# Rework of the prompt sliding-window attention pipeline: softmax normalisation folded into the probability transposes, a third score buffer, and a new instruction order on three engines

A Trainium2 kernel in raw Bass, reviewed for correctness before it was run.

## The reference

~~~python
import jax, jax.numpy as jnp
from jax import lax
import numpy as np
D_MODEL = 1024
BATCH = 1
SEQ = 1024
DEPTH = 2
DEC_BATCH = 8
DEC_SEQ = 1
PAST_LEN = 1024
PAGE_SIZE = 128
HEAD_DIM = 64
N_A_HEADS = 8
A_WIDTH = N_A_HEADS * HEAD_DIM
N_Q_HEADS = 8
N_KV_HEADS = 2
GQA_GROUP = N_Q_HEADS // N_KV_HEADS
B_WIDTH = N_Q_HEADS * HEAD_DIM
KV_WIDTH = N_KV_HEADS * HEAD_DIM
MIX_WIDTH = A_WIDTH + B_WIDTH
DECAY_LORA = 64
AAA_LORA = 64
GATE_LORA = 160
A_PROJ = 3 * A_WIDTH + DECAY_LORA + AAA_LORA + GATE_LORA
B_PROJ = B_WIDTH + 2 * KV_WIDTH
IN_PROJ = A_PROJ + B_PROJ
WINDOW = 128
BLOCK = WINDOW
WIN_BUF = min(WINDOW, PAST_LEN)
D_FF = -(-8 * D_MODEL // (3 * 256)) * 256
ROPE_THETA = 10000.0
NORM_EPS = 1e-5
LNX_EPS = 64e-5
ATTN_SCALE = HEAD_DIM ** -0.5
kernel_name = "hybrid_rwkv7_swa_sink_decoder_step"
F32 = jnp.float32
def rmsnorm(x, g):
    xf = x.astype(F32)
    y = xf * lax.rsqrt(jnp.mean(xf * xf, axis=-1, keepdims=True) + NORM_EPS)
    return (y * g.astype(F32)).astype(x.dtype)
def rope(x, positions):
    half = HEAD_DIM // 2
    inv = ROPE_THETA ** (-jnp.arange(half, dtype=F32) / half)
    ang = positions.astype(F32)[:, None] * inv[None, :]
    cos = jnp.cos(ang)[:, None, :]
    sin = jnp.sin(ang)[:, None, :]
    xf = x.astype(F32)
    x1, x2 = xf[..., :half], xf[..., half:]
    return jnp.concatenate([x1 * cos - x2 * sin, x2 * cos + x1 * sin], axis=-1).astype(x.dtype)
def sink_softmax(s, mask, sink):
    s = jnp.where(mask, s, -jnp.inf)
    m = jnp.maximum(jnp.max(s, axis=-1, keepdims=True), sink)
    p = jnp.exp(s - m)
    return p / (jnp.sum(p, axis=-1, keepdims=True) + jnp.exp(sink - m))
def rwkv7_scan(r, decay, k, v, a_, b_, S0):
    def step(S, inp):
        r_t, w_t, k_t, v_t, a_t, b_t = inp
        sa = jnp.einsum('bhij,bhj->bhi', S, a_t)
        S = S * w_t[:, :, None, :] + sa[..., None] * b_t[:, :, None, :] + v_t[..., None] * k_t[:, :, None, :]
        y = jnp.einsum('bhij,bhj->bhi', S, r_t)
        return S, y
    seq = tuple(jnp.swapaxes(t, 0, 1) for t in (r, decay, k, v, a_, b_))
    S, y = lax.scan(step, S0, seq)
    return jnp.swapaxes(y, 0, 1), S
def rwkv7_mix(pa, shift_prev, S0, W, l):
    Bn, T, _ = pa.shape
    prev = jnp.concatenate([shift_prev[:, None].astype(pa.dtype), pa[:, :-1]], axis=1)
    xs = pa + W['mu'][l] * (prev - pa)
    r, k, v, wlo, alo, glo = jnp.split(
        xs, [A_WIDTH, 2 * A_WIDTH, 3 * A_WIDTH, 3 * A_WIDTH + DECAY_LORA, 3 * A_WIDTH + DECAY_LORA + AAA_LORA], axis=-1)
    w = -jax.nn.softplus(-(W['w0'][l] + jnp.tanh(wlo) @ W['w_decay_up'][l]).astype(F32)) - 0.5
    decay = jnp.exp(-jnp.exp(w))
    a = jax.nn.sigmoid((W['a0'][l] + alo @ W['w_a_up'][l]).astype(F32))
    g = jax.nn.sigmoid(glo) @ W['w_g_up'][l]
    hs = lambda t: t.reshape(Bn, T, N_A_HEADS, HEAD_DIM)
    kk = hs((k * W['k_k'][l]).astype(F32))
    kk = kk / jnp.maximum(jnp.sqrt(jnp.sum(kk * kk, axis=-1, keepdims=True)), 1e-12)
    k_mod = k.astype(F32) * (1.0 + (a - 1.0) * W['k_a'][l].astype(F32))
    rh, kh, vh, ah, dh = hs(r.astype(F32)), hs(k_mod), hs(v.astype(F32)), hs(a), hs(decay)
    y, S = rwkv7_scan(rh, dh, kh, vh, -kk, kk * ah, S0.astype(F32))
    mean = jnp.mean(y, axis=-1, keepdims=True)
    var = jnp.mean(jnp.square(y - mean), axis=-1, keepdims=True)
    yn = ((y - mean) * lax.rsqrt(var + LNX_EPS)).reshape(Bn, T, A_WIDTH)
    yn = yn * W['lnx_g'][l].astype(F32) + W['lnx_b'][l].astype(F32)
    bonus = (jnp.sum(rh * kh * W['r_k'][l].astype(F32), axis=-1, keepdims=True) * vh).reshape(Bn, T, A_WIDTH)
    out = (yn + bonus) * g.astype(F32)
    return out.astype(pa.dtype), pa[:, -1], S
def swa_banded(q, k, v, sink):
    Bn, T = q.shape[0], q.shape[1]
    nb = T // BLOCK
    qb = q.reshape(Bn, nb, BLOCK, N_KV_HEADS, GQA_GROUP, HEAD_DIM)
    def band(t):
        tb = t.reshape(Bn, nb, BLOCK, N_KV_HEADS, HEAD_DIM)
        prev = jnp.concatenate([jnp.zeros_like(tb[:, :1]), tb[:, :-1]], axis=1)
        return jnp.concatenate([prev, tb], axis=2)
    kb, vb = band(k), band(v)
    s = jnp.einsum('bnqkgd,bnskd->bnkgqs', qb, kb).astype(F32) * ATTN_SCALE
    i = jnp.arange(BLOCK)
    j = jnp.arange(2 * BLOCK)
    n = jnp.arange(nb)
    diff = i[:, None] - j[None, :] + BLOCK
    kpos = n[:, None] * BLOCK - BLOCK + j[None, :]
    mask = ((diff >= 0) & (diff < WINDOW))[None] & (kpos >= 0)[:, None, :]
    mask = mask[None, :, None, None]
    p = sink_softmax(s, mask, sink[None, None, :, :, None, None])
    o = jnp.einsum('bnkgqs,bnskd->bnqkgd', p.astype(vb.dtype), vb)
    return o.reshape(Bn, T, B_WIDTH)
def swa_step(q, k, v, kbuf, vbuf, sink, positions):
    Bn, T = q.shape[0], q.shape[1]
    kc = jnp.concatenate([kbuf.astype(k.dtype), k], axis=1)
    vc = jnp.concatenate([vbuf.astype(v.dtype), v], axis=1)
    qg = q.reshape(Bn, T, N_KV_HEADS, GQA_GROUP, HEAD_DIM)
    s = jnp.einsum('btkgd,bskd->bkgts', qg, kc).astype(F32) * ATTN_SCALE
    kpos = positions[0] - WIN_BUF + jnp.arange(WIN_BUF + T)
    diff = positions[:, None] - kpos[None, :]
    mask = ((diff >= 0) & (diff < WINDOW))[None, None, None]
    p = sink_softmax(s, mask, sink[None, :, :, None, None])
    o = jnp.einsum('bkgts,bskd->btkgd', p.astype(vc.dtype), vc).reshape(Bn, T, B_WIDTH)
    return o, kc[:, -WIN_BUF:], vc[:, -WIN_BUF:]
def decoder_layer(x, l, positions, shift_prev, S0, kbuf, vbuf, W):
    Bn, T, _ = x.shape
    h = rmsnorm(x, W['attn_norm'][l])
    proj = h @ W['w_in'][l]
    pa, pb = proj[..., :A_PROJ], proj[..., A_PROJ:]
    ya, new_shift, S_new = rwkv7_mix(pa, shift_prev, S0, W, l)
    q = pb[..., :B_WIDTH].reshape(Bn, T, N_Q_HEADS, HEAD_DIM)
    k = pb[..., B_WIDTH:B_WIDTH + KV_WIDTH].reshape(Bn, T, N_KV_HEADS, HEAD_DIM)
    v = pb[..., B_WIDTH + KV_WIDTH:].reshape(Bn, T, N_KV_HEADS, HEAD_DIM)
    q = rope(q, positions)
    k = rope(k, positions)
    sink = W['sinks'][l].reshape(N_KV_HEADS, GQA_GROUP).astype(F32)
    if kbuf is None:
        yb = swa_banded(q, k, v, sink)
        new_k, new_v = k[:, T - WIN_BUF:], v[:, T - WIN_BUF:]
    else:
        yb, new_k, new_v = swa_step(q, k, v, kbuf, vbuf, sink, positions)
    mixed = jnp.concatenate([ya, yb.astype(ya.dtype)], axis=-1) @ W['w_out'][l]
    x = x + mixed
    h2 = rmsnorm(x, W['ffn_norm'][l])
    x = x + (jax.nn.silu(h2 @ W['w_gate'][l]) * (h2 @ W['w_up'][l])) @ W['w_down'][l]
    return x, new_shift, S_new, new_k, new_v
def setup_inputs(seed: int = 0) -> dict:
    key = jax.random.key(seed)
    ks = iter(jax.random.split(key, 32))
    nrm = lambda shape, scale: scale * jax.random.normal(next(ks), shape, F32)
    x_prompt = nrm((BATCH, SEQ, D_MODEL), 1.0)
    x_sample = nrm((DEC_BATCH, DEC_SEQ, D_MODEL), 1.0)
    state_rwkv = nrm((DEPTH, DEC_BATCH, N_A_HEADS, HEAD_DIM, HEAD_DIM), 0.2)
    state_shift = nrm((DEPTH, DEC_BATCH, A_PROJ), 1.0)
    cache_k_win = nrm((DEPTH, DEC_BATCH, WIN_BUF, N_KV_HEADS, HEAD_DIM), 1.0)
    cache_v_win = nrm((DEPTH, DEC_BATCH, WIN_BUF, N_KV_HEADS, HEAD_DIM), 1.0)
    attn_norm = 1.0 + nrm((DEPTH, D_MODEL), 0.02)
    w_in = nrm((DEPTH, D_MODEL, IN_PROJ), D_MODEL ** -0.5)
    mu = jax.random.uniform(next(ks), (DEPTH, A_PROJ), F32)
    w0 = jax.random.uniform(next(ks), (DEPTH, A_WIDTH), F32, -6.0, -0.5)
    w_decay_up = nrm((DEPTH, DECAY_LORA, A_WIDTH), 0.1 * DECAY_LORA ** -0.5)
    a0 = nrm((DEPTH, A_WIDTH), 0.1)
    w_a_up = nrm((DEPTH, AAA_LORA, A_WIDTH), 0.5 * AAA_LORA ** -0.5)
    w_g_up = nrm((DEPTH, GATE_LORA, A_WIDTH), GATE_LORA ** -0.5)
    k_k = 0.85 + nrm((DEPTH, A_WIDTH), 0.05)
    k_a = 1.0 + nrm((DEPTH, A_WIDTH), 0.05)
    r_k = nrm((DEPTH, N_A_HEADS, HEAD_DIM), 0.1)
    lnx_g = 1.0 + nrm((DEPTH, A_WIDTH), 0.02)
    lnx_b = nrm((DEPTH, A_WIDTH), 0.02)
    sinks = nrm((DEPTH, N_Q_HEADS), 0.5)
    w_out = nrm((DEPTH, MIX_WIDTH, D_MODEL), MIX_WIDTH ** -0.5)
    ffn_norm = 1.0 + nrm((DEPTH, D_MODEL), 0.02)
    w_gate = nrm((DEPTH, D_MODEL, D_FF), D_MODEL ** -0.5)
    w_up = nrm((DEPTH, D_MODEL, D_FF), D_MODEL ** -0.5)
    w_down = nrm((DEPTH, D_FF, D_MODEL), D_FF ** -0.5)
    final_norm = 1.0 + nrm((D_MODEL,), 0.02)
    return {"x_prompt": x_prompt, "x_sample": x_sample, "state_rwkv": state_rwkv, "state_shift": state_shift,
            "cache_k_win": cache_k_win, "cache_v_win": cache_v_win, "attn_norm": attn_norm, "w_in": w_in,
            "mu": mu, "w0": w0, "w_decay_up": w_decay_up, "a0": a0, "w_a_up": w_a_up, "w_g_up": w_g_up,
            "k_k": k_k, "k_a": k_a, "r_k": r_k, "lnx_g": lnx_g, "lnx_b": lnx_b, "sinks": sinks,
            "w_out": w_out, "ffn_norm": ffn_norm, "w_gate": w_gate, "w_up": w_up, "w_down": w_down,
            "final_norm": final_norm}
def reference(x_prompt, x_sample, state_rwkv, state_shift, cache_k_win, cache_v_win, attn_norm, w_in, mu, w0,
              w_decay_up, a0, w_a_up, w_g_up, k_k, k_a, r_k, lnx_g, lnx_b, sinks, w_out, ffn_norm, w_gate, w_up,
              w_down, final_norm):
    W = dict(attn_norm=attn_norm, w_in=w_in, mu=mu, w0=w0, w_decay_up=w_decay_up, a0=a0, w_a_up=w_a_up,
             w_g_up=w_g_up, k_k=k_k, k_a=k_a, r_k=r_k, lnx_g=lnx_g, lnx_b=lnx_b, sinks=sinks, w_out=w_out,
             ffn_norm=ffn_norm, w_gate=w_gate, w_up=w_up, w_down=w_down)
    Bp, Tp = x_prompt.shape[0], x_prompt.shape[1]
    Ts = x_sample.shape[1]
    pos_p = jnp.arange(Tp, dtype=jnp.int32)
    pos_s = PAST_LEN + jnp.arange(Ts, dtype=jnp.int32)
    xp, xs = x_prompt, x_sample
    p_S, p_sh, p_k, p_v = [], [], [], []
    s_S, s_sh, s_k, s_v = [], [], [], []
    for l in range(DEPTH):
        shift0 = jnp.zeros((Bp, A_PROJ), xp.dtype)
        S0 = jnp.zeros((Bp, N_A_HEADS, HEAD_DIM, HEAD_DIM), F32)
        xp, sh, S, kw, vw = decoder_layer(xp, l, pos_p, shift0, S0, None, None, W)
        p_S.append(S); p_sh.append(sh); p_k.append(kw); p_v.append(vw)
        xs, sh, S, kw, vw = decoder_layer(xs, l, pos_s, state_shift[l], state_rwkv[l], cache_k_win[l],
                                          cache_v_win[l], W)
        s_S.append(S); s_sh.append(sh); s_k.append(kw); s_v.append(vw)
    y_prompt = rmsnorm(xp, final_norm)
    y_sample = rmsnorm(xs, final_norm)
    return (y_prompt, y_sample, jnp.stack(p_S), jnp.stack(p_sh), jnp.stack(p_k), jnp.stack(p_v),
            jnp.stack(s_S), jnp.stack(s_sh), jnp.stack(s_k), jnp.stack(s_v))
_drawn_inputs = setup_inputs
def setup_inputs(seed=0):
    import zlib
    import numpy as np
    out = dict(_drawn_inputs(seed))
    spreads = {}
    factors = {'w_decay_up': 8.0,
     'lnx_g': 5.024,
     'lnx_b': 4.817,
     'sinks': 8.0,
     'ffn_norm': 2.679,
     'final_norm': 2.802}
    for name, (base, spread) in spreads.items():
        noise = np.random.default_rng([zlib.crc32(name.encode()), seed]).standard_normal(out[name].shape)
        drawn = base * np.exp(spread * noise) if base else spread * noise
        out[name] = __import__('jax').numpy.asarray(drawn.astype(out[name].dtype))
    for name, factor in factors.items():
        out[name] = (out[name] * factor).astype(out[name].dtype)
    return out
~~~

## The kernel before

This version passed the check below.

Parts that the change does not touch are left out, as marked.

~~~python
from contextlib import ExitStack
import numpy as np
import concourse.bass as bass
from concourse import mybir
F32 = mybir.dt.float32
F32R = mybir.dt.float32r
ALU = mybir.AluOpType
ACT = mybir.ActivationFunctionType
AX = mybir.AxisListType
L = 2
DM = 1024
KT = DM // 128
NP_, NS = 1024, 8
T = NP_ + NS
NC3, CW = 3, T // 3
HD = 64
NPAIR = 4
CH = 64
NCH = NP_ // CH
FF = 2816
NFF = FF // 128
NIN = 21
UL = NIN + 2 * KT + 3 * NFF
U = 1024
NR = NFF // 2
FF0 = NIN + 2 * KT
WIN = 128
NBLK = NP_ // WIN
CDEC = float(np.exp(-0.5))
SCALE = HD ** -0.5
EPS, LNX_EPS = 1e-5, 64e-5
ENGINES = ("tensor", "vector", "scalar", "pool")
CREDIT = 200
PAR = {}
# ... lines 35 to 39 left out
NPAR = _at
CST = {}
# ... lines 42 to 45 left out
NCST = _at
CHUNK_CREDIT = 200
# ... lines 48 to 77 left out
class Chunk:
    def __init__(self, steps, own):
        self.steps, self.own, self.n = steps, own, 0
    def begin(self):
        self.n = 0
    def step(self, name=None):
# ... lines 84 to 89 left out
def chunk_at(steps, own, name, l, c, n=NCH):
# ... lines 91 to 94 left out
    return l * (n * per_round[own]) + (c * per_round[own] + (CHUNK_CREDIT + off))
def bcast(v, axis, n):
    v = v.unsqueeze(axis)
    shape = list(v.shape)
# ... lines 99 to 111 left out
BASE = 16512
END = 229344
HH, HL, PJ = 0, KT * T, 2 * KT * T
EX = PJ + NIN * T
TOTAL = (END - BASE) // 4
RING = TOTAL - 9 * U
FIXED = RING - NCST - 160
def program(nc, d, steps):
    with ExitStack() as ctx:
        fence = ctx.enter_context(nc.sbuf_tensor("fence", [128, (nc.sbuf_bytes_remaining - 64) // 4], F32))
# ... lines 122 to 133 left out
        bank = [ctx.enter_context(nc.psum_tensor(f"bank{i}", [128, 512], F32)) for i in range(8)]
# ... lines 135 to 150 left out
        sp = Space(nc, "s_", (EX, FIXED))
        raw9 = sp("raw_last", 15 * 9)[:, :].rearrange("p (k t) -> p k t", k=15)
        shd = sp("shift_in", 15 * 8)[:, :].rearrange("p (k t) -> p k t", k=15)
        edge = sp("edge", 15 * 8)[:, :].rearrange("p (k t) -> p k t", k=15)
        dif = sp("diff", T)
        rstd = sp("rstd", 3 * CW)[:, :].rearrange("p (c t) -> p c t", c=3)
        lo_h, lo_l = (HH, HH + 4 * T), (HL, HL + 4 * T)
        sp = Space(nc, "a_", lo_h, lo_l, (EX + 384, FIXED), (RING, TOTAL))
        sp("free_cos", T), sp("free_sin", T)
        amask = sp("amask", 2 * 256)
        vp = [sp(f"v_padded{e}", 2 * 192)[:, :].rearrange("p (g d) -> p g d", g=2) for e in range(2)]
        kd = sp("k_twice", 2 * (WIN + T))[:, :].rearrange("p (g t) -> p g t", g=2)
        sp("spare", 4 * 256)
        sm = [v[:, :].rearrange("p (h t) -> p h t", h=8) for v in (sp("scores", 8 * 256), at("a_scores_odd", 8 * 256, HH))]
        stat = sp("stats", 128)
        sp("free_mats", 5 * 128)
        sel = sp("select", 4 * 128)
        pT = sp("probs_t", 16 * 128)[:, :].rearrange("p (h t) -> p h t", h=16)
        vblk = sp("v_block", 128)
        sp("free_tmp", 3 * CW)
        kro = sp("k_tail", 136)
        Kw = sp("k_window", 8 * 128)[:, :].rearrange("p (b t) -> p b t", b=8)
        Vw = sp("v_window", 8 * 128)[:, :].rearrange("p (b t) -> p b t", b=8)
        VwT = sp("v_window_t", 8 * 128)[:, :].rearrange("p (b t) -> p b t", b=8)
        qz, pTd, ov = sp("q_dec", 64), sp("probs_dec_t", 64), sp("o_dec", 64)
        smd = sp("scores_dec", 1024)[:, :].rearrange("p (b t) -> p b t", b=8)
# ... lines 177 to 182 left out
        KEY_BANKS = (3, 4, 5, 6, 7, 0)
        ROPE_AT = {0: (0, 1), 1: (2,)}
        QT = PJ + 15 * T
# ... lines 186 to 203 left out
        NX = at("c_NX", 4096, EX)[:, :].rearrange("p (f b s) -> p f b s", f=2, b=32)
# ... lines 205 to 217 left out
        GM = [at(f"c_gram{q}", 1024, RING + 1024 * q)[:, :].rearrange("p (e k t) -> p e k t", e=2, k=4) for q in range(2)]
        BKT = at("c_BK_t", 512, RING + 2048)[:, :].rearrange("p (k t) -> p k t", k=4)
        AV = [at(f"c_SA_V{q}", 512, RING + 2560 + 512 * q)[:, :].rearrange("p (e k t) -> p e k t", e=2, k=4) for q in range(2)]
# ... lines 221 to 226 left out
        HEAD = (lo, hi)
# ... lines 228 to 236 left out
        SD = at("states", 2048, EX)[:, :].rearrange("p (k b i) -> p k b i", k=4, b=8)
# ... lines 238 to 244 left out
        CENTRE_AT = {7: 0, 8: 1, 9: 2, 10: 3, 11: 4, 12: 5, 14: 6}
        SQUARE_AT = {8: 0, 9: 1, 10: 2, 11: 3, 12: 4, 13: 5, 15: 6}
        NORM_AT = {9: 0, 10: 1, 11: 2, 12: 3, 13: 4, 14: 5}
        OUT_BANKS = (0, 1, 3)
        NORMED = (0, 2, 4, 6, 8, 9, 10, 11)
        out_order = lambda k, c: 2 * k + c if c < 2 else 2 * KT + k
        out_at = lambda i: divmod(i, 2) if i < 2 * KT else (i - 2 * KT, 2)
        sem = lambda n: ctx.enter_context(nc.semaphore(n))
# ... lines 253 to 267 left out
        PER_SLOT = (35, 34, 34)
# ... lines 269 to 277 left out
        DOWN, DOWN_LAST = (6, 7), (6, 7, 3, 4)
# ... lines 279 to 387 left out
        def _(eng):
# ... lines 389 to 396 left out
            for l in e.layers(L):
# ... lines 398 to 428 left out
                def out_low(c, o):
                    eng.wait_ge(scalar_steps, e.at(f"out_high{c}{o}"))
                    eng.wait_ge(tensor_steps, e.at(f"bkt{11 + 2 * c}"))
                    eng.tensor_tensor(hl[:, o, cs(c)], proj[:, 4 + o, cs(c)], hh[:, o, cs(c)].bitcast(F32), ALU.subtract).then_inc(pool_steps, e.step(f"out_low{c}{o}"))
                kept_low = d["att_keep"].rearrange("p (k t) -> p k t", k=4)
                eng.wait_ge(att_out, e.at("att_out"))
# ... lines 435 to 453 left out
            for c in range(NC3):
                for k in range(1, KT):
                    eng.wait_ge(scalar_steps, e.at(f"nf_sq{c}{k}"))
                    if k > 1:
                        eng.wait_ge(pool_steps, e.mine())
                    eng.tensor_tensor(acc[:, c, :], acc[:, c, :] if k > 1 else sq[:, 0, :], sq[:, k, :], ALU.add).then_inc(pool_steps, e.step(f"nf_sum{c}{k}"))
        @block.scalar
        def _(eng):
# ... lines 462 to 479 left out
            def root(p, c):
                eng.wait_ge(tensor_steps, e.at(f"{p}_ss{c}"))
                a(std[:, c, :], bank[c if p == "nf" else 6 + c % 2][:, 0:CW], ACT.Sqrt, bias=eps_rms, scale=1.0 / DM).then_inc(scalar_steps, e.step(f"{p}_std{c}"))
            eng.wait_ge(vector_steps, e.at("eps"))
            for l in e.layers(L):
                def high(c):
# ... lines 486 to 489 left out
                    for k in range(KT):
                        if l:
                            eng.wait_ge(vector_steps, e.at(f"ff{NR - 1}_add{c}{k}", back=1))
                        a(hh[:, k, cs(c)], x[:, k, cs(c)], ACT.Copy, scale=pc("an", k)).then_inc(scalar_steps, e.step(f"n1_high{c}{k}"))
                eng.wait_ge(par_in, 16 * (l + 1))
                if l == 0:
# ... lines 496 to 524 left out
                    eng.wait_ge(scalar_steps, e.at("kd12"))
                    eng.copy(kro[64 * g:64 * g + 64, :], kd[64 * g:64 * g + 64, g, NP_:NP_ + 136]).then_inc(scalar_steps, e.step(f"k_tail{g}"))
                eng.wait_ge(scalar_steps, e.mine())
                eng.wait_ge(window_in, e.at("window_in"))
                eng.copy(Kw[:, :, 127], kro[:, 128:136]).then_inc(scalar_steps, e.step("k_new"))
                eng.wait_ge(vector_steps, e.at(f"win_ev{NIN - 1}2"))
                eng.copy(Vw[:, :, 127], proj[:, 20, NP_:T]).then_inc(scalar_steps, e.step("v_new"))
                eng.wait_ge(pool_steps, e.at("att_zero"))
                eng.wait_ge(vector_steps, e.at("rq_add42"))
                def blocks(n, q, S, M, V):
                    o = 1 - q
                    st = lambda w, h, k=8: stat[:, 64 * q + 8 * w + h:64 * q + 8 * w + h + k]
                    if V:
                        val.begin()
                        eng.wait_ge(tensor_val, at_block("tensor_val", "vt", l, n - 1))
                        eng.wait_ge(tensor_val, at_block("tensor_val", "pv", l, n - 2))
                        eng.copy(vp[o][:, :, 64:128], bank[7][:, 0:128].rearrange("p (g t) -> p g t", g=2)).then_inc(scalar_val, val.step("vp"))
                        eng.wait_ge(tensor_val, at_block("tensor_val", "pt1", l, n - 1))
                        eng.copy(pT[:, 4:8, :], bank[5][:, :].rearrange("p (h t) -> p h t", h=4)).then_inc(scalar_val, val.step("ptc1"))
                    if M:
                        soft.begin()
                        eng.wait_ge(vector_att, at_block("vector_att", "negmax", l, n))
                        for h in range(4):
                            a(sm[q][:, h, :], sm[q][:, h, :], ACT.Exp, bias=st(2, h, 1), accum_out=st(3, h, 1)).then_inc(scalar_soft, soft.step(f"exp{h}"))
                    if V:
                        eng.wait_ge(tensor_val, at_block("tensor_val", "pt3", l, n - 1))
                        eng.copy(pT[:, 12:16, :], bank[5][:, :].rearrange("p (h t) -> p h t", h=4)).then_inc(scalar_val, val.step("ptc3"))
                    if M:
                        for h in range(4, 8):
                            a(sm[q][:, h, :], sm[q][:, h, :], ACT.Exp, bias=st(2, h, 1), accum_out=st(3, h, 1)).then_inc(scalar_soft, soft.step(f"exp{h}"))
                        a(st(5, 0), st(4, 0), ACT.Exp).then_inc(scalar_soft, soft.step("sinkexp"))
                        if V:
                            eng.wait_ge(tensor_val, at_block("tensor_val", "vt", l, n - 1))
                        eng.copy(vblk[:, :], proj[:, 20, slice(n * WIN, (n + 1) * WIN)]).then_inc(scalar_soft, soft.step("vblk"))
                    if M:
                        eng.wait_ge(vector_soft, at_block("vector_soft", "recip", l, n))
                        for h in range(5, 8):
                            a(sm[q][:, h, :], sm[q][:, h, :], ACT.Copy, scale=st(6, h, 1)).then_inc(scalar_soft, soft.step("p_last" if h == 7 else None))
                    if V:
                        eng.wait_ge(tensor_val, at_block("tensor_val", "pv", l, n - 1))
                        eng.copy(hh[:, 4:8, slice((n - 1) * WIN, n * WIN)], bank[6][:, :].rearrange("p (k t) -> p k t", k=4)
                                 ).then_inc(scalar_val, val.step("high"))
                blocks(-1, 1, S=True, M=False, V=False)
                blocks(0, 0, S=True, M=True, V=False)
                for n in range(1, NBLK - 1):
                    blocks(n, n % 2, S=True, M=True, V=True)
                blocks(NBLK - 1, 1, S=False, M=True, V=True)
                blocks(NBLK, 0, S=False, M=False, V=True)
                eng.wait_ge(tensor_steps, e.at("d_qz"))
                eng.copy(qz[:, :], bank[1][:, 0:64]).then_inc(scalar_steps, e.step("d_qz_c"))
                eng.wait_ge(vector_steps, e.at("d_sub"))
                a(smd[0:8, :, :], smd[0:8, :, :], ACT.Exp).then_inc(scalar_steps, e.step("d_exp"))
                a(stat[0:8, 8:16], stat[0:8, 0:8], ACT.Exp, bias=par[0:8, PAR["sinkcol"]:PAR["sinkcol"] + 1],
                         scale=-1.0).then_inc(scalar_steps, e.step("d_sinkexp"))
                for q in range(2):
                    eng.wait_ge(tensor_steps, e.at(f"d_vt{q}"))
# ... lines 581 to 593 left out
                def lora(o):
                    eng.wait_ge(tensor_steps, e.at(f"lora{o}"))
                    for q in range(2):
                        a(lw[:, o, 8 * q:8 * q + 8, 1:65], bank[q][:, :].rearrange("p (n t) -> p n t", n=8),
                                 ACT.Sigmoid, bias=pc("w0", o)).then_inc(scalar_steps, e.step(f"lw{o}{q}"))
                    for q in range(2):
                        a(bb[:, o, 512 * q:512 * q + 512], bank[3 + q][:, :], ACT.Sigmoid, bias=pc("a0", o)).then_inc(scalar_steps, e.step(f"a{o}{q}"))
                    a(lwd[:, o, :], bank[2][:, 0:8], ACT.Sigmoid, bias=pc("w0", o)).then_inc(scalar_steps, e.step())
                    a(bb[:, o, NP_:T], bank[2][:, 8:16], ACT.Sigmoid, bias=pc("a0", o)).then_inc(scalar_steps, e.step(f"lora_ev{o}"))
                    if o > 1:
                        eng.wait_ge(vector_steps, e.at(f"kmod{o - 2}"))
                    eng.wait_ge(scalar_steps, e.mine())
                    a(at_[o % 2][:, :], bb[:, o, :], ACT.Identity, bias=omka[:, o:o + 1], scale=pc("k_a", o)).then_inc(scalar_steps, e.step(f"a_term{o}"))
                lora(0)
                lora(1)
# ... lines 609 to 614 left out
                for o in range(4):
                    eng.wait_ge(vector_steps, e.at(f"log_sum{o}"))
                    a(e2_flat[:, o, :], lw_flat[:, o, :], ACT.Exp, scale=CDEC).then_inc(scalar_steps, e.step(f"exp_up{o}"))
                    eng.wait_ge(scalar_steps, e.mine())
                    a(lw_flat[:, o, :], lw_flat[:, o, :], ACT.Exp, scale=-CDEC).then_inc(scalar_steps, e.step(f"exp_down{o}"))
                a(wdec, lwd, ACT.Exp, scale=-CDEC).then_inc(scalar_steps, e.step("wdec"))
                eng.wait_ge(vector_steps, e.at("b_dec"))
                for f in range(2):
# ... lines 623 to 660 left out
                def y_root(m):
                    eng.wait_ge(vector_steps, e.at(f"y_ss{m}"))
                    a(yss[:, :], yss[:, :], ACT.Sqrt, bias=eps_lnx, scale=1.0 / HD).then_inc(scalar_steps, e.step(f"y_rt{m}"))
                def out_high(c, o):
                    eng.copy(hh[:, o, cs(c)], proj[:, 4 + o, cs(c)]).then_inc(scalar_steps, e.step(f"out_high{c}{o}"))
# ... lines 666 to 789 left out
            for c in range(NC3):
                for k in range(KT):
                    eng.wait_ge(vector_steps, e.at(f"ff{NR - 1}_add{c}{k}", back=1))
                    if c:
                        eng.wait_ge(pool_steps, e.at(f"nf_sum{c - 1}{max(k, 1)}"))
                    a(sq[:, k, :], x[:, k, cs(c)], ACT.Square).then_inc(scalar_steps, e.step(f"nf_sq{c}{k}"))
                    if c and k == 5:
# ... lines 797 to 799 left out
        def _(eng):
# ... lines 801 to 816 left out
            def final(l, c, k):
                if k == 0:
# ... lines 819 to 821 left out
                    eng.wait_ge(const_in, 32)
                stt(x[:, k, cs(c)], x[:, k, cs(c)], fng[:, k:k + 1], rstd[:, c, :], ALU.mult, ALU.mult).then_inc(vector_steps, e.step(f"nf{c}_n{k}", ahead=l - e.l))
            eng.memset(eps_rms, EPS).then_inc(vector_steps, e.step())
            eng.memset(eps_lnx, LNX_EPS).then_inc(vector_steps, e.step("eps"))
            for l in e.layers(L):
                eng.wait_ge(par_in, 16 * (l + 1))
                ts(negkk, par[:, PAR["k_k"]:PAR["k_k"] + 4], -1.0, None, ALU.mult).then_inc(vector_steps, e.step())
                ts(omka, par[:, PAR["k_a"]:PAR["k_a"] + 4], -1.0, 1.0, ALU.mult, ALU.add).then_inc(vector_steps, e.step())
                if l == 0:
                    for c in range(NC3):
# ... lines 832 to 834 left out
                for c in range(NC3):
                    for k in range(1, KT):
                        eng.wait_ge(scalar_steps, e.at(f"n1_sq{c}{k}"))
                        if k > 1:
                            eng.wait_ge(vector_steps, e.mine())
                        tt(acc[:, c, :], acc[:, c, :] if k > 1 else sq[:, 0, :], sq[:, k, :], ALU.add).then_inc(vector_steps, e.step(f"n1_sum{c}" if k == KT - 1 else None))
                for c in range(NC3):
                    inverse("n1", c)
                eng.wait_ge(vector_steps, e.mine())
                def shifted(k):
# ... lines 845 to 847 left out
                    eng.wait_ge(vector_steps, e.at(f"win_ev{k}{NC3 - 1}"))
                    tt(dif[:, 0:NP_ - 1], proj[:, k, 0:NP_ - 1], proj[:, k, 1:NP_], ALU.subtract).then_inc(vector_steps, e.step(f"shift_dif{k}"))
                    eng.wait_ge(vector_steps, e.at(f"shift_dif{k}"))
                    stt(proj[:, k, 1:NP_], dif[:, 0:NP_ - 1], par[:, PAR["mu"] + k:PAR["mu"] + k + 1], proj[:, k, 1:NP_],
                        ALU.mult, ALU.add).then_inc(vector_steps, e.step(f"shifted{k}"))
                def rope(p, c):
                    qt = proj[:, 15 + p, cs(c)]
                    if p == 0:
                        eng.wait_ge(*((rope_in, e.at("rope_in")) if c < 2 else (rope2_in, e.at("rope2_in"))))
                    eng.wait_ge(tensor_steps, e.at(f"rq_rot{p}{c}"))
                    eng.wait_ge(vector_steps, e.at(f"rq_add{p - int(c == 0)}{(c - 1) % 3}") if p or c else e.at("shifted14"))
                    tt(rt[:, :], bank[6 + (3 * p + c) % 2][:, 0:CW], sin_of(c), ALU.mult).then_inc(vector_steps, e.step(f"rq_sin{p}{c}"))
                    tt(qt, qt, cos_of(c), ALU.mult).then_inc(vector_steps, e.step(f"rq_cos{p}{c}"))
                    eng.wait_ge(vector_steps, e.at(f"rq_cos{p}{c}"))
                    tt(qt, qt, rt[:, :], ALU.add).then_inc(vector_steps, e.step(f"rq_add{p}{c}"))
                if l:
                    eng.wait_ge(spill, e.at("spill"))
# ... lines 865 to 876 left out
                eng.wait_ge(shift_in, e.at("shift_in"))
                tt(edge, shd, raw9[:, :, 1:9], ALU.subtract).then_inc(vector_steps, e.step())
                eng.wait_ge(vector_steps, e.mine())
                tt(proj[:, 0:15, 0], proj[:, 0:15, 0], dif[:, 0:15], ALU.subtract).then_inc(vector_steps, e.step())
                tt(edge, edge, bcast(mu, 2, 8), ALU.mult).then_inc(vector_steps, e.step())
                eng.wait_ge(vector_steps, e.mine())
                tt(proj[:, 0:15, NP_:T], raw9[:, :, 1:9], edge, ALU.add).then_inc(vector_steps, e.step("edge_put"))
                eng.wait_ge(mask_in, e.at("mask_in"))
                eng.sem_inc(vector_idle, 1)
                sink = par[:, PAR["sink"]:PAR["sink"] + 8]
                eng.wait_ge(pool_steps, e.at("att_zero"))
                def blocks(n, q, S, M, V):
                    o = 1 - q
                    st = lambda w, q: stat[:, 64 * q + 8 * w:64 * q + 8 * w + 8]
                    mine = lambda: eng.wait_ge(vector_att, at_block("vector_att", att.n, l, n + 1))
                    if V:
                        val.begin()
                        eng.wait_ge(tensor_val, at_block("tensor_val", "pt0", l, n - 1))
                        eng.wait_ge(tensor_val, at_block("tensor_val", "pv", l, n - 2))
                        eng.tensor_copy(pT[:, 0:4, :], bank[4][:, :].rearrange("p (h t) -> p h t", h=4)).then_inc(vector_val, val.step("ptc0"))
                    if S:
                        att.begin()
                        mk = amask[:, 256:512] if V or M else amask[:, 0:256]
                        if V:
                            eng.wait_ge(tensor_val, at_block("tensor_val", "pt3", l, n - 1))
                        for b in range(4):
                            eng.wait_ge(tensor_att, at_block("tensor_att", f"s{b // 2}", l, n + 1))
                            h = 4 * (b // 2) + b % 2
                            stt(sm[o][:, h:h + 3:2, :], bank[b][:, :].rearrange("p (h t) -> p h t", h=2), SCALE,
                                bcast(mk, 1, 2), ALU.mult, ALU.add).then_inc(vector_att, att.step(f"sc{b}"))
                            if b == 0 and V:
                                eng.wait_ge(tensor_val, at_block("tensor_val", "pt2", l, n - 1))
                                eng.tensor_copy(pT[:, 8:12, :], bank[4][:, :].rearrange("p (h t) -> p h t", h=4)).then_inc(vector_val, val.step("ptc2"))
                    if V and not S:
                        eng.wait_ge(tensor_val, at_block("tensor_val", "pt2", l, n - 1))
                        eng.tensor_copy(pT[:, 8:12, :], bank[4][:, :].rearrange("p (h t) -> p h t", h=4)).then_inc(vector_val, val.step("ptc2"))
                    if M:
                        soft.begin()
                        den, se, rd = st(3, q), st(5, q), st(6, q)
                        eng.wait_ge(scalar_soft, at_block("scalar_soft", "sinkexp", l, n))
                        tt(den, den, se, ALU.add).then_inc(vector_soft, soft.step("den"))
                        eng.wait_ge(vector_soft, at_block("vector_soft", "den", l, n))
                        eng.reciprocal(rd, den).then_inc(vector_soft, soft.step("recip"))
                        eng.wait_ge(vector_soft, at_block("vector_soft", "recip", l, n))
                        for h in range(5):
                            ts(sm[q][:, h, :], sm[q][:, h, :], rd[:, h:h + 1], None, ALU.mult).then_inc(vector_soft, soft.step("p_last" if h == 4 else None))
                    if S:
                        mine()
                        mx, nmx, sk = st(0, o), st(2, o), st(4, o)
                        eng.tensor_reduce(mx, sm[o], AX.X, ALU.max).then_inc(vector_att, att.step())
                        mine()
                        tt(mx, mx, sink, ALU.max).then_inc(vector_att, att.step())
                        mine()
                        tt(sk, sink, mx, ALU.subtract).then_inc(vector_att, att.step())
                        ts(nmx, mx, -1.0, None, ALU.mult).then_inc(vector_att, att.step("negmax"))
                    if V:
                        blk = slice((n - 1) * WIN, n * WIN)
                        eng.wait_ge(scalar_val, at_block("scalar_val", "high", l, n - 1))
                        tt(hl[:, 4:8, blk], bank[6][:, :].rearrange("p (k t) -> p k t", k=4), hh[:, 4:8, blk].bitcast(F32),
                           ALU.subtract).then_inc(vector_val, val.step("low"))
                blocks(-1, 1, S=True, M=False, V=False)
                blocks(0, 0, S=True, M=True, V=False)
                for n in range(1, NBLK - 1):
                    blocks(n, n % 2, S=True, M=True, V=True)
                blocks(NBLK - 1, 1, S=False, M=True, V=True)
                blocks(NBLK, 0, S=False, M=False, V=True)
                eng.wait_ge(vector_steps, e.mine())
                for q in range(2):
                    eng.wait_ge(tensor_steps, e.at(f"d_s{q}"))
                    ts(smd[0:8, 4 * q:4 * q + 4, :], bank[2 + q][0:8, :].rearrange("p (b t) -> p b t", b=4), SCALE, None, ALU.mult).then_inc(vector_steps, e.step())
                eng.wait_ge(vector_steps, e.mine())
                dm, dd, dr = stat[0:8, 0:8], stat[0:8, 48:56], stat[0:8, 56:64]
                bcol = lambda v: bcast(v, 2, 128)
                eng.tensor_reduce(dm, smd[0:8], AX.X, ALU.max).then_inc(vector_steps, e.step())
                eng.wait_ge(vector_steps, e.mine())
                ts(dm, dm, par[0:8, PAR["sinkcol"]:PAR["sinkcol"] + 1], None, ALU.max).then_inc(vector_steps, e.step())
                eng.wait_ge(vector_steps, e.mine())
                tt(smd[0:8], smd[0:8], bcol(dm), ALU.subtract).then_inc(vector_steps, e.step("d_sub"))
                eng.wait_ge(scalar_steps, e.at("d_exp"))
                eng.tensor_reduce(dd, smd[0:8], AX.X, ALU.add).then_inc(vector_steps, e.step())
                eng.wait_ge(scalar_steps, e.at("d_sinkexp"))
                eng.wait_ge(vector_steps, e.mine())
                tt(dd, dd, stat[0:8, 8:16], ALU.add).then_inc(vector_steps, e.step())
                eng.wait_ge(vector_steps, e.mine())
                eng.reciprocal(dr, dd).then_inc(vector_steps, e.step())
# ... lines 962 to 964 left out
                tt(hl[:, 4:8, NP_:T], bank[0][:, 0:32].rearrange("p (k t) -> p k t", k=4), hh[:, 4:8, NP_:T].bitcast(F32),
                          ALU.subtract).then_inc(vector_steps, e.step("att_low_dec"))
                heads = c_("heads").rearrange("p (k h) -> p k h", k=4)
                kkv = par[:, PAR["k_k"]:PAR["k_k"] + 4]
                eng.wait_ge(shift_out, e.at("shift_out"))
                eng.wait_ge(k_out, e.at("k_out"))
                eng.wait_ge(window_out, e.at("window_out"))
                tt(hk, heads, bcast(kkv, 2, 8), ALU.mult).then_inc(vector_steps, e.step())
                eng.wait_ge(vector_steps, e.mine())
                tt(hk, hk, bcast(kkv, 2, 8), ALU.mult).then_inc(vector_steps, e.step("heads_kk"))
                tt(hr, heads, bcast(par[:, PAR["r_k"]:PAR["r_k"] + 4], 2, 8), ALU.mult).then_inc(vector_steps, e.step("heads_r_k"))
                def log_sum(o):
                    eng.wait_ge(scalar_steps, e.at(f"lw{o}1"))
                    eng.wait_ge(pool_steps, e.at("lw_zero"))
                    eng.wait_ge(lora_in, e.at("lora_in"))
                    eng.tensor_tensor_scan(lw_flat[:, o, :], smask[:, :], lw_flat[:, o, :], 0.0, ALU.mult, ALU.add).then_inc(vector_steps, e.step(f"log_sum{o}"))
                def scaled(o):
                    eng.wait_ge(scalar_steps, e.at(f"exp_down{o}"))
# ... lines 983 to 987 left out
                for c in range(NC3):
                    eng.wait_ge(scalar_steps, e.at(f"knorm{c}"))
                    ts(nrm[0:8, cs(c)], nrm[0:8, cs(c)], 1e-12, None, ALU.max).then_inc(vector_steps, e.step())
                    eng.wait_ge(vector_steps, e.mine())
                    eng.reciprocal(nrm[0:8, cs(c)], nrm[0:8, cs(c)]).then_inc(vector_steps, e.step(f"kk_recip{c}"))
                for o in range(4):
                    kt = proj[:, 4 + o, :]
                    for c in range(NC3):
                        eng.wait_ge(tensor_steps, e.at(f"kk_spread{o}"))
                        stt(nkk[:, o, cs(c)], bank[5 + c][:, 0:CW], negkk[:, o:o + 1], kt[:, cs(c)], ALU.mult, ALU.mult).then_inc(vector_steps, e.step(f"nkk{o}" if c == 2 else None))
                    if o > 1:
                        log_sum(o)
                    eng.wait_ge(scalar_steps, e.at(f"a_term{o}"))
                    eng.wait_ge(pool_steps, e.at(f"ksq{o}"))
                    eng.wait_ge(vector_steps, e.at(f"nkk{o}"))
                    tt(kt, kt, at_[o % 2][:, :], ALU.mult).then_inc(vector_steps, e.step(f"kmod{o}"))
                    stt(bb[:, o, :], nkk[:, o, :], -1.0, bb[:, o, :], ALU.mult, ALU.mult).then_inc(vector_steps, e.step(f"b{o}"))
                    if o:
                        scaled(o - 1)
# ... lines 1007 to 1027 left out
                def eliminate(f, first, last):
                    N, W = elim[f], inv[f][:, :].rearrange("p (t s) -> p t s", t=32)
                    for j in range(first, last):
                        left, done = 31 - j, j + 1
                        pr = prod[f][:, 0:left * done].rearrange("p (t s) -> p t s", t=left)
                        eng.wait_ge(vector_steps, e.mine() if j > first else e.at(f"N_in{f}11") if j == 0 else e.at(f"gone{f}_{j - 1}"))
                        tt(pr, bcast(N[:, 32 * j + j + 1:32 * j + 32], 2, done), bcast(W[:, j, 0:done], 1, left), ALU.mult).then_inc(vector_steps, e.step())
                        eng.wait_ge(vector_steps, e.mine())
                        tt(W[:, j + 1:32, 0:done], W[:, j + 1:32, 0:done], pr, ALU.add).then_inc(vector_steps, e.step(f"gone{f}_{j}"))
                def blocks_out(f, h, w):
                    r = block_rows(h, w)
# ... lines 1039 to 1066 left out
                def y_centre(m):
                    v = heads_of(yt[m % 5][:, :])
                    eng.wait_ge(scalar_steps, e.at(f"y_ev{2 * m + 1}"))
                    if m:
                        eng.wait_ge(vector_steps, e.at(f"y_centred{m - 1}"))
                    eng.tensor_reduce(ymu[:, :], v, AX.X, ALU.add).then_inc(vector_steps, e.step(f"y_mu{m}"))
                    eng.wait_ge(vector_steps, e.at(f"y_mu{m}"))
                    stt(v, bcast(ymu[:, :], 2, HD), -1.0 / HD, v, ALU.mult, ALU.add).then_inc(vector_steps, e.step(f"y_centred{m}"))
# ... lines 1075 to 1107 left out
                FIRST = (0, 0, 5, 9, 12, 15, 19, 22, 27, 31)
# ... lines 1109 to 1347 left out
        def _(eng):
# ... lines 1349 to 1372 left out
            for l in e.layers(L):
# ... lines 1374 to 1410 left out
                def blocks(n, q, S, M, V):
# ... lines 1412 to 1415 left out
                        val.begin()
                    def probs_t(w):
                        if w == 0:
                            eng.wait_ge(vector_val, at_block("vector_val", "ptc2", l, n - 2))
                        elif w == 1:
                            eng.wait_ge(scalar_val, at_block("scalar_val", "ptc3", l, n - 2))
                        elif w == 2:
                            eng.wait_ge(vector_val, at_block("vector_val", "ptc0", l, n - 1))
                        else:
                            eng.wait_ge(scalar_val, at_block("scalar_val", "ptc1", l, n - 1))
                        for k in range(4):
                            h, kt = (4 * w + k) // 2, k % 2
                            last = mm(bank[4 + w % 2][:, 128 * k:128 * k + 128], sm[o][:, h, 128 * kt:128 * kt + 128], ident,
                                      is_transpose=True, start=True, stop=True)
                        last.then_inc(tensor_val, val.step(f"pt{w}"))
                    def scores(g):
                        for h in range(2):
                            eng.wait_ge(vector_att, at_block("vector_att", f"sc{2 * g + h}", l, n))
                        for p in range(2):
                            for h in range(2):
                                last = mm(bank[2 * g + h][:, 256 * p:256 * p + 256], proj[HEAD[h], 15 + 2 * g + p, slice((n + 1) * WIN, (n + 2) * WIN)],
                                          kd[HEAD[h], g, slice((n + 1) * WIN, (n + 3) * WIN)], start=True, stop=True)
                        last.then_inc(tensor_att, att.step(f"s{g}"))
                    if V:
                        eng.wait_ge(scalar_soft, at_block("scalar_soft", "vblk", l, n - 1))
                        eng.wait_ge(scalar_val, at_block("scalar_val", "vp", l, n - 2))
                        mm(bank[7][:, 0:128], vblk[:, :], ident, is_transpose=True, start=True, stop=True).then_inc(tensor_val, val.step("vt"))
                        eng.wait_ge(vector_soft, at_block("vector_soft", "p_last", l, n - 1))
                        eng.wait_ge(scalar_soft, at_block("scalar_soft", "p_last", l, n - 1))
                        probs_t(0)
                        probs_t(1)
                    if S:
                        scores(0)
                    if V:
                        probs_t(2)
                        probs_t(3)
                    if S:
                        scores(1)
                    if V:
                        eng.wait_ge(vector_val, at_block("vector_val", "low", l, n - 2))
                        eng.wait_ge(scalar_val, at_block("scalar_val", "vp", l, n - 1))
                        eng.wait_ge(vector_val, at_block("vector_val", "ptc2", l, n - 1))
                        eng.wait_ge(scalar_val, at_block("scalar_val", "ptc3", l, n - 1))
                        for p in range(4):
                            for h in range(2):
                                for kt in range(2):
                                    v = vp[(q + kt) % 2][:, p // 2, (64 - 64 * h):(192 - 64 * h)]
                                    last = mm(bank[6][:, 128 * p:128 * p + 128], v, pT[:, 2 * (2 * p + h) + kt, :],
                                              start=(h, kt) == (0, 0), stop=(h, kt) == (1, 1))
                        last.then_inc(tensor_val, val.step("pv"))
                blocks(-1, 1, S=True, M=False, V=False)
                blocks(0, 0, S=True, M=True, V=False)
# ... lines 1468 to 1470 left out
                blocks(NBLK, 0, S=False, M=False, V=True)
                eng.wait_ge(vector_val, at_block("vector_val", "low", l, NBLK - 1))
                eng.wait_ge(mask_in, e.at("mask_in"))
                for h in range(8):
# ... lines 1475 to 1827 left out
def _consts():
    C = np.zeros((128, NCST), np.float32)
# ... lines 1830 to 1857 left out
    S = np.zeros((2, 2, 128, 128), np.float32)
# ... lines 1859 to 1879 left out
def _lay_out(i):
    A = {k: np.asarray(v) for k, v in i.items()}
# ... lines 1882 to 1918 left out
_OUT = {"o_y": (128, KT * T), "o_ps": (L, 128, 256), "o_shift": (L, 128, 135), "o_pk": (L, 128, 128), "o_pv": (L, 128, 128),
        "o_ss": (L, 128, 2048), "o_sk": (L, 128, 1024), "o_sv": (L, 128, 1024)}
def _declare(nc, arrays):
    d = {n: nc.dram_tensor(n, a.shape, F32, kind="ExternalInput").ap() for n, a in arrays.items()}
    for n, s in _OUT.items():
        d[n] = nc.dram_tensor(n, s, F32, kind="ExternalOutput").ap()
    d["x_keep"] = nc.dram_tensor("x_keep", (128, KT * T), F32).ap()
    d["att_keep"] = nc.dram_tensor("att_keep", (128, 4 * T), F32R).ap()
# ... lines 1927 to 1950 left out
~~~

## The change

The change takes the softmax division off the vector and scalar engines. Vector builds eight diagonal matrices `dg` from the reciprocals, and the tensor engine multiplies the unnormalised exponentials by them, so one matmul both transposes and normalises. A third score buffer lets the scores of block n+1 be masked while blocks n and n-1 are still in use. The order of work on tensor, vector and scalar is rearranged so that scores, row maxima and exponentials start earlier in each round.

~~~diff
--- before.py
+++ after.py
@@ -159,10 +159,10 @@
         sp("free_cos", T), sp("free_sin", T)
         amask = sp("amask", 2 * 256)
         vp = [sp(f"v_padded{e}", 2 * 192)[:, :].rearrange("p (g d) -> p g d", g=2) for e in range(2)]
         kd = sp("k_twice", 2 * (WIN + T))[:, :].rearrange("p (g t) -> p g t", g=2)
-        sp("spare", 4 * 256)
-        sm = [v[:, :].rearrange("p (h t) -> p h t", h=8) for v in (sp("scores", 8 * 256), at("a_scores_odd", 8 * 256, HH))]
+        dg = sp("diag_recip", 8 * 128)[:, :].rearrange("p (h t) -> p h t", h=8)
+        sm = [v[:, :].rearrange("p (h t) -> p h t", h=8) for v in (sp("scores", 8 * 256), at("a_scores_1", 8 * 256, HH), at("a_scores_2", 8 * 256, RING + 5088))]
         stat = sp("stats", 128)
         sp("free_mats", 5 * 128)
         sel = sp("select", 4 * 128)
         pT = sp("probs_t", 16 * 128)[:, :].rearrange("p (h t) -> p h t", h=16)
@@ -533,34 +533,33 @@
                 eng.wait_ge(vector_steps, e.at("rq_add42"))
                 def blocks(n, q, S, M, V):
                     o = 1 - q
                     st = lambda w, h, k=8: stat[:, 64 * q + 8 * w + h:64 * q + 8 * w + h + k]
+                    def exps(first, last):
+                        for h in range(first, last):
+                            a(sm[n % 3][:, h, :], sm[n % 3][:, h, :], ACT.Exp, bias=st(2, h, 1), accum_out=st(3, h, 1)).then_inc(scalar_soft, soft.step(f"exp{h}"))
+                    if M:
+                        soft.begin()
+                        eng.wait_ge(vector_att, at_block("vector_att", "negmax", l, n))
+                        exps(0, 4)
                     if V:
                         val.begin()
                         eng.wait_ge(tensor_val, at_block("tensor_val", "vt", l, n - 1))
                         eng.wait_ge(tensor_val, at_block("tensor_val", "pv", l, n - 2))
                         eng.copy(vp[o][:, :, 64:128], bank[7][:, 0:128].rearrange("p (g t) -> p g t", g=2)).then_inc(scalar_val, val.step("vp"))
                         eng.wait_ge(tensor_val, at_block("tensor_val", "pt1", l, n - 1))
                         eng.copy(pT[:, 4:8, :], bank[5][:, :].rearrange("p (h t) -> p h t", h=4)).then_inc(scalar_val, val.step("ptc1"))
                     if M:
-                        soft.begin()
-                        eng.wait_ge(vector_att, at_block("vector_att", "negmax", l, n))
-                        for h in range(4):
-                            a(sm[q][:, h, :], sm[q][:, h, :], ACT.Exp, bias=st(2, h, 1), accum_out=st(3, h, 1)).then_inc(scalar_soft, soft.step(f"exp{h}"))
+                        exps(4, 6)
                     if V:
                         eng.wait_ge(tensor_val, at_block("tensor_val", "pt3", l, n - 1))
                         eng.copy(pT[:, 12:16, :], bank[5][:, :].rearrange("p (h t) -> p h t", h=4)).then_inc(scalar_val, val.step("ptc3"))
                     if M:
-                        for h in range(4, 8):
-                            a(sm[q][:, h, :], sm[q][:, h, :], ACT.Exp, bias=st(2, h, 1), accum_out=st(3, h, 1)).then_inc(scalar_soft, soft.step(f"exp{h}"))
+                        exps(6, 8)
                         a(st(5, 0), st(4, 0), ACT.Exp).then_inc(scalar_soft, soft.step("sinkexp"))
                         if V:
                             eng.wait_ge(tensor_val, at_block("tensor_val", "vt", l, n - 1))
                         eng.copy(vblk[:, :], proj[:, 20, slice(n * WIN, (n + 1) * WIN)]).then_inc(scalar_soft, soft.step("vblk"))
-                    if M:
-                        eng.wait_ge(vector_soft, at_block("vector_soft", "recip", l, n))
-                        for h in range(5, 8):
-                            a(sm[q][:, h, :], sm[q][:, h, :], ACT.Copy, scale=st(6, h, 1)).then_inc(scalar_soft, soft.step("p_last" if h == 7 else None))
                     if V:
                         eng.wait_ge(tensor_val, at_block("tensor_val", "pv", l, n - 1))
                         eng.copy(hh[:, 4:8, slice((n - 1) * WIN, n * WIN)], bank[6][:, :].rearrange("p (k t) -> p k t", k=4)
                                  ).then_inc(scalar_val, val.step("high"))
@@ -888,48 +887,55 @@
                 def blocks(n, q, S, M, V):
                     o = 1 - q
                     st = lambda w, q: stat[:, 64 * q + 8 * w:64 * q + 8 * w + 8]
                     mine = lambda: eng.wait_ge(vector_att, at_block("vector_att", att.n, l, n + 1))
+                    nxt = sm[(n + 1) % 3]
+                    def probs_copy(w):
+                        eng.wait_ge(tensor_val, at_block("tensor_val", f"pt{w}", l, n - 1))
+                        if w == 0:
+                            eng.wait_ge(tensor_val, at_block("tensor_val", "pv", l, n - 2))
+                        eng.tensor_copy(pT[:, 4 * w:4 * w + 4, :], bank[4][:, :].rearrange("p (h t) -> p h t", h=4)).then_inc(vector_val, val.step(f"ptc{w}"))
+                    def masked(b):
+                        mk = amask[:, 256:512] if V or M else amask[:, 0:256]
+                        eng.wait_ge(tensor_att, at_block("tensor_att", f"s{b // 2}", l, n + 1))
+                        h = 4 * (b // 2) + b % 2
+                        stt(nxt[:, h:h + 3:2, :], bank[b][:, :].rearrange("p (h t) -> p h t", h=2), SCALE,
+                            bcast(mk, 1, 2), ALU.mult, ALU.add).then_inc(vector_att, att.step(f"sc{b}"))
                     if V:
                         val.begin()
-                        eng.wait_ge(tensor_val, at_block("tensor_val", "pt0", l, n - 1))
-                        eng.wait_ge(tensor_val, at_block("tensor_val", "pv", l, n - 2))
-                        eng.tensor_copy(pT[:, 0:4, :], bank[4][:, :].rearrange("p (h t) -> p h t", h=4)).then_inc(vector_val, val.step("ptc0"))
                     if S:
                         att.begin()
-                        mk = amask[:, 256:512] if V or M else amask[:, 0:256]
-                        if V:
-                            eng.wait_ge(tensor_val, at_block("tensor_val", "pt3", l, n - 1))
-                        for b in range(4):
-                            eng.wait_ge(tensor_att, at_block("tensor_att", f"s{b // 2}", l, n + 1))
-                            h = 4 * (b // 2) + b % 2
-                            stt(sm[o][:, h:h + 3:2, :], bank[b][:, :].rearrange("p (h t) -> p h t", h=2), SCALE,
-                                bcast(mk, 1, 2), ALU.mult, ALU.add).then_inc(vector_att, att.step(f"sc{b}"))
-                            if b == 0 and V:
-                                eng.wait_ge(tensor_val, at_block("tensor_val", "pt2", l, n - 1))
-                                eng.tensor_copy(pT[:, 8:12, :], bank[4][:, :].rearrange("p (h t) -> p h t", h=4)).then_inc(vector_val, val.step("ptc2"))
-                    if V and not S:
-                        eng.wait_ge(tensor_val, at_block("tensor_val", "pt2", l, n - 1))
-                        eng.tensor_copy(pT[:, 8:12, :], bank[4][:, :].rearrange("p (h t) -> p h t", h=4)).then_inc(vector_val, val.step("ptc2"))
+                        if n > 1:
+                            eng.wait_ge(tensor_val, at_block("tensor_val", "pt3", l, n - 2))
+                        masked(0)
+                    if V:
+                        probs_copy(0)
+                    if S:
+                        masked(1)
+                        masked(2)
+                    if V:
+                        probs_copy(2)
+                    if S:
+                        masked(3)
+                        mine()
+                        mx, nmx, sk = st(0, o), st(2, o), st(4, o)
+                        eng.tensor_reduce(mx, nxt, AX.X, ALU.max).then_inc(vector_att, att.step())
+                        mine()
+                        tt(mx, mx, sink, ALU.max).then_inc(vector_att, att.step())
+                        mine()
+                        tt(sk, sink, mx, ALU.subtract).then_inc(vector_att, att.step())
+                        ts(nmx, mx, -1.0, None, ALU.mult).then_inc(vector_att, att.step("negmax"))
                     if M:
                         soft.begin()
                         den, se, rd = st(3, q), st(5, q), st(6, q)
                         eng.wait_ge(scalar_soft, at_block("scalar_soft", "sinkexp", l, n))
                         tt(den, den, se, ALU.add).then_inc(vector_soft, soft.step("den"))
                         eng.wait_ge(vector_soft, at_block("vector_soft", "den", l, n))
                         eng.reciprocal(rd, den).then_inc(vector_soft, soft.step("recip"))
+                        if n > 0:
+                            eng.wait_ge(tensor_val, at_block("tensor_val", "pt3", l, n - 1))
                         eng.wait_ge(vector_soft, at_block("vector_soft", "recip", l, n))
-                        for h in range(5):
-                            ts(sm[q][:, h, :], sm[q][:, h, :], rd[:, h:h + 1], None, ALU.mult).then_inc(vector_soft, soft.step("p_last" if h == 4 else None))
-                    if S:
-                        mine()
-                        mx, nmx, sk = st(0, o), st(2, o), st(4, o)
-                        eng.tensor_reduce(mx, sm[o], AX.X, ALU.max).then_inc(vector_att, att.step())
-                        mine()
-                        tt(mx, mx, sink, ALU.max).then_inc(vector_att, att.step())
-                        mine()
-                        tt(sk, sink, mx, ALU.subtract).then_inc(vector_att, att.step())
-                        ts(nmx, mx, -1.0, None, ALU.mult).then_inc(vector_att, att.step("negmax"))
+                        tt(dg, bcast(ident, 1, 8), bcast(rd, 2, 128), ALU.mult).then_inc(vector_soft, soft.step("diag"))
                     if V:
                         blk = slice((n - 1) * WIN, n * WIN)
                         eng.wait_ge(scalar_val, at_block("scalar_val", "high", l, n - 1))
                         tt(hl[:, 4:8, blk], bank[6][:, :].rearrange("p (k t) -> p k t", k=4), hh[:, 4:8, blk].bitcast(F32),
@@ -1424,10 +1430,10 @@
                         else:
                             eng.wait_ge(scalar_val, at_block("scalar_val", "ptc1", l, n - 1))
                         for k in range(4):
                             h, kt = (4 * w + k) // 2, k % 2
-                            last = mm(bank[4 + w % 2][:, 128 * k:128 * k + 128], sm[o][:, h, 128 * kt:128 * kt + 128], ident,
-                                      is_transpose=True, start=True, stop=True)
+                            last = mm(bank[4 + w % 2][:, 128 * k:128 * k + 128], sm[(n - 1) % 3][:, h, 128 * kt:128 * kt + 128], dg[:, h, :],
+                                      start=True, stop=True)
                         last.then_inc(tensor_val, val.step(f"pt{w}"))
                     def scores(g):
                         for h in range(2):
                             eng.wait_ge(vector_att, at_block("vector_att", f"sc{2 * g + h}", l, n))
@@ -1435,23 +1441,22 @@
                             for h in range(2):
                                 last = mm(bank[2 * g + h][:, 256 * p:256 * p + 256], proj[HEAD[h], 15 + 2 * g + p, slice((n + 1) * WIN, (n + 2) * WIN)],
                                           kd[HEAD[h], g, slice((n + 1) * WIN, (n + 3) * WIN)], start=True, stop=True)
                         last.then_inc(tensor_att, att.step(f"s{g}"))
+                    if S:
+                        scores(0)
                     if V:
                         eng.wait_ge(scalar_soft, at_block("scalar_soft", "vblk", l, n - 1))
                         eng.wait_ge(scalar_val, at_block("scalar_val", "vp", l, n - 2))
                         mm(bank[7][:, 0:128], vblk[:, :], ident, is_transpose=True, start=True, stop=True).then_inc(tensor_val, val.step("vt"))
-                        eng.wait_ge(vector_soft, at_block("vector_soft", "p_last", l, n - 1))
-                        eng.wait_ge(scalar_soft, at_block("scalar_soft", "p_last", l, n - 1))
+                        eng.wait_ge(vector_soft, at_block("vector_soft", "diag", l, n - 1))
                         probs_t(0)
                         probs_t(1)
                     if S:
-                        scores(0)
+                        scores(1)
                     if V:
                         probs_t(2)
                         probs_t(3)
-                    if S:
-                        scores(1)
                     if V:
                         eng.wait_ge(vector_val, at_block("vector_val", "low", l, n - 2))
                         eng.wait_ge(scalar_val, at_block("scalar_val", "vp", l, n - 1))
                         eng.wait_ge(vector_val, at_block("vector_val", "ptc2", l, n - 1))
~~~

## The check

The check is the build for the chip, then a run in the instruction-level simulator with its race detector on. The run must end, and the outputs must be finite and agree with the reference within bounds. The ways it can end:

A. it passes
B. a data race: two accesses to the same memory (SBUF, PSUM or DRAM) that nothing orders, a PSUM bank conflict among them
C. a semaphore race: a wait that different increments can meet, or an increment or clear that is not ordered with a wait and can change what the wait sees
D. deadlock or hang: instructions wait on each other for ever, whether the build finds the cycle, the simulator stops, or the run times out
E. NaN or inf turns up in an output or on the way
F. wrong values: finite, but they differ from the reference by more than the check allows
G. a read of memory that was never written or still holds another tile's data, or an access out of bounds
H. the build refuses the kernel: no space, an operand or instruction that the hardware rules do not allow, or a check of the builder such as low-precision accumulation
I. the chip stops the program with an error

## The review, before the run

**Score buffers, three deep.** Block m lives in `sm[m % 3]`. Vector in trip n writes `nxt = sm[(n + 1) % 3]`, last used by block n-2. The tensor engine reads block n-2 in its trip n-1, which is `tensor_val` round n-2. The guard is `if n > 1: eng.wait_ge(tensor_val, at_block("tensor_val", "pt3", l, n - 2))`, before `masked(0)`. This is the right round, and pt0 to pt2 increment earlier on the same semaphore. Trips -1, 0 and 1 are the first uses in a layer. The four `masked` calls cover heads {0,2}, {1,3}, {4,6} and {5,7}, so nothing unwritten is read.

**Exponentials to tensor.** Scalar rewrites `sm[n % 3]` in place after `negmax` n. Vector waits for `sinkexp` n, the ninth increment of that scalar round, so all eight exponentials have landed. `diag` follows, and tensor waits for `diag` n-1 before `probs_t(0)`. The removed `p_last` waits are covered through this chain.

**`dg`, a single buffer.** It is written in trip n and read by pt0 to pt3 in tensor's trip n+1. The next write waits for `pt3` n-1, skipped only at n = 0. Within vector, `recip` is waited for before `dg` is formed.

**`stat`, two parities.** `nmx` and `sk` for block n+1 are now written before the M part of trip n. The old readers are scalar's exponentials and `sinkexp` of block n-1. Vector already waited for `sinkexp` n-1 in trip n-1, so this is safe. The `accum_out` writes of block n+1 follow `negmax` n+1, which is issued after vector's wait on `recip` n-1, so the old denominators are consumed.

**Counts per round.**
- `vector_att`: 4 + 4 = 8.
- `vector_soft`: den, recip, diag = 3.
- `scalar_soft`: 8 + sinkexp + vblk = 10.
- `vector_val`: 3. `scalar_val`: 4. `tensor_val`: 6. `tensor_att`: 2.

Each is constant over its eight rounds. Each visible semaphore has one incrementing engine, and step order matches program order. In layer 0, round -1 waits fall under the credit of 200.

**PSUM banks.** Banks 0 and 1 are rewritten after `sc0` and `sc1` of the previous round, banks 2 and 3 after `sc2` and `sc3`. Bank 4 alternates pt0, ptc0, pt2, ptc2, and bank 5 does the same with scalar. Bank 6 waits for `low` n-2, and `low` waits for `high`. Bank 7 waits for `vp` n-2. No two engines share a bank unordered.

**Deadlock.** In trip n, s0 needs only sc0 and sc1 of the previous trip. pt0 and pt1 need diag n-1. s1 needs sc2 and sc3 of the previous trip. pt2 needs ptc0, which needs s0 and pt0. pt3 needs ptc1, which needs `negmax` n from vector's trip n-1. `sinkexp` n follows ptc3, diag n follows pt3, and pv needs `low` n-2 from the trip before. There is no cycle, and trips 7 and 8 drop the S or M parts consistently.

**Numerics.** `sm.T @ diag(1/den)` is the normalised transpose. Exponentials are bounded by the row maximum, so zeros meet only finite values. Each start/stop matmul writes its own 128 columns and accumulates nothing across them. The Trainium skill's PSUM page says a first matmul clears accumulate bits, not data, so the other columns survive.

**Shapes and rules.** `bcast(ident, 1, 8)` and `bcast(rd, 2, 128)` both give [128, 8, 128], and both operands start at partition 0. `ident` must be visible in the vector function. `heads` is already read there with no adjacent constant wait, so ordering of the constants through other waits looks established.

**Least trusted: `at("a_scores_2", 8 * 256, RING + 5088)`.** RING is 43992 and TOTAL 53208, so it occupies ring offsets 5088 to 7136 of 9216. If the hidden allocator is first-fit and the constants are moderate in size, the windows end near 4104 and `scores_dec` near 5128 or 5320. An overlap is then likely with `scores_dec`. Vector writes that after `d_s`, which tensor issues after all block reads. A strictly sequential allocator would instead put `v_window` there, and a hidden load during attention could also collide. The offset leaves exactly 4·T words above its start, which looks computed. Reusing `spare` for `dg` keeps the allocation size at 1024.

Chances: A 70%, B 11%, C 2%, D 2%, E 1%, F 6%, G 2%, H 5%, I 1%.

Forecast: A

## The result

The version passed the check. It also gave the right result on a Trainium2 chip.

## Which parts matter

Each of these was run through the same check:

- the change without its part at lines 545 to 554 (from `soft.begin()`) of the kernel before: failed with a data race ("RaceCondition: Single-core race (core 0) / READ(a_scores_86) without proper synchronization with prior op WRITE(a_scores_86) which is Activation instruction #98, but this READ is only synchronized with Activation instructions through #95. / Prior Instruction I-1525 : ACT Activation wait:S[vector_scores]>=208 out=[dt.float32@a_scores_86_set:[[2048, 128], [1, 256]], dt.float32@a_stats_89_set+24:[[128, 128], [1, 1]]] in=[dt.float32@a_scores_86_set:[[2048, 128], [1, 256]], dt.float32@a_stats_89_set+16:[[128, 128], [1, 1]], 1, 0] func=ActivationFunctionType.E")

## Why

**Each head exponentiated once (the part a run decides).** Scalar now runs `exps(0, 4)`, `exps(4, 6)` and `exps(6, 8)`. These cover eight heads, each read and written in place once, all after the wait on `negmax` n.

With lines 545 to 554 put back, the new `exps(0, 4)` stays in front of the old loop over `range(4)`, so in trips where `q` equals `n % 3`, trip 0 among them, heads 0 to 3 are exponentiated twice. The report fits that. Its prior instruction waits for 208, which is the credit of 200 plus the eighth `vector_att` increment of round 0, `negmax`. Offsets +24 and +16 in `stat` are `st(3, 0)` and `st(2, 0)`, with parity 0.

That is head 0 in trip 0 of layer 0. V is false there, so the leftover `sm[q]` loop follows with no wait on scalar's own writes. The reading instruction is not printed; the leftover loop is the natural candidate. This run does not test the other guards.

**Three score buffers.** Vector's trip n writes `sm[(n + 1) % 3]`, last used by block n-2. Tensor reads block n-2 in trip n-1, and `at_block("tensor_val", "pt3", l, n - 2)` orders the two. At n = 2, block 3 reuses `sm[0]` after block 0's last transpose.

Two buffers with the old guard would not fit the new order. In vector's code `masked(0)` comes first and `probs_copy(0)` later; in tensor's code `probs_t(2)` comes before `probs_t(3)`. With two buffers and the old wait kept in front, `masked(0)` would wait for pt3 n-1. That lies behind pt2, which waits for `ptc0`, which vector issues only after `masked(0)`: a deadlock (not run). A wait per head could be looser, since `masked(0)` writes heads 0 and 2, which pt0 and pt1 read.

**One `dg`.** Tensor waits for `diag` n-1 before `probs_t(0)`, and vector waits for `pt3` n-1 before rewriting `dg`. Vector's earlier wait on `sinkexp` n points the same way, because scalar waits for pt3 before `ptc3`, then issues `exps(6, 8)` and `sinkexp`. Whether the explicit wait could be dropped is not run.

**Statistics written earlier.** `negmax` for n+1 shares a parity with block n-1. In trip n-1 vector had already waited for `sinkexp` n-1 and for `recip` n-1, so old biases and denominators are consumed. The M part of trip n-1 comes before the S part of trip n whichever of the two parts stands first within a trip, so moving `if S` ahead of `if M` keeps that order.

**Instruction order.** Tensor issues s0, vt, pt0, pt1, s1, pt2, pt3, pv. Vector issues masked 0, copy 0, masked 1 and 2, copy 2, masked 3. Every wait shown points to work earlier in the round or in a previous round. If vector put `masked(2)` before `probs_copy(0)` while tensor kept `scores(1)` after `probs_t(3)`, then masked 2 would wait for s1, s1 would sit behind pt2, and pt2 would wait for the later `ptc0` (not run).

**Values.** The matmul gives `sm[m, j] * rd[m]`, since all other entries of `dg[:, h, :]` are zero. Exponentials are bounded by the row maximum, so those zeros meet finite numbers; an infinity would have spread as NaN through the sum. Each matmul has `start=True, stop=True` on its own 128 columns. The Trainium skill's PSUM page says such a start clears bits, not data, so neighbouring columns survive.

**Not settled.** The neighbours of `a_scores_2` at `RING + 5088` depend on lines left out. The clean run shows no conflict there but does not show the line that orders it. No run tests the other guards singly, and none shows the speed gained.

## On a chip

The version has given the right result on a Trainium2 chip, so the simulator pass was confirmed there. That result does not cover every timing. The Trainium skill's PSUM page says the hardware does not arbitrate two engines on one bank and quadrant, so the safety of all eight banks rests on the waits in the code.

## The review in hindsight

The forecast was right. The deciding steps were the round arithmetic for `sm[m % 3]` against `pt3` n-2, the parity check on `stat`, and the walk through s0, pt0, pt1, s1, pt2 and pt3 that found no cycle. Each was tied to a wait in the code.

The review counted eight exponentials per round, but did not say that the three ranges are disjoint and that each head is rewritten in place only once. The run with a part left out failed with a race on exactly such a score buffer, so this deserved its own line.

The place it left most open was `a_scores_2` at `RING + 5088`, where it guessed how the hidden allocator fills its regions. The visible code could not close that, and the review marked it as least trusted.

## What to carry to other kernels

When a loop over an in-place update is split into several pieces, check that the pieces cover each index exactly once and that no old piece remains. A second in-place pass by the scalar or vector engine over the same data needs a wait that covers the first pass, or an explicit drain between them; the race reported with the old lines restored fits that. Such a wait would remove the race but would not make a repeated exponential right. When work is moved a trip earlier, recompute for each reused buffer which round last read it, and match that number to the wait.
